# A change to a kernel

A Trainium2 kernel in raw Bass. Each change is traced through the code before it is run; then its result is given, and at the end why.

## The inputs

From the reference program:

~~~python
D_MODEL = 1024
BATCH = 1
SEQ = 256
DEPTH = 1
N_META = 16
BLOCK = 128
PAD_FRONT = BLOCK - N_META
N_HEADS = 8
QK_NOPE = 64
QK_ROPE = 32
V_DIM = 64
Q_LORA = 256
KV_LORA = 128
ROPE_THETA = 10000.0
ATTN_SCALE = (QK_NOPE + QK_ROPE) ** -0.5
ATTN_WIDTH = N_HEADS * V_DIM
CONV_DIM = 512
CONV_GROUPS = 8
CONV_W = 3
MIX_WIDTH = ATTN_WIDTH + CONV_DIM
IN_COLS = Q_LORA + KV_LORA + QK_ROPE + 3 * CONV_DIM
SPLITS = [Q_LORA, Q_LORA + KV_LORA, Q_LORA + KV_LORA + QK_ROPE,
          Q_LORA + KV_LORA + QK_ROPE + CONV_DIM, Q_LORA + KV_LORA + QK_ROPE + 2 * CONV_DIM]
N_GROUPS = 4
EXPERTS_PER_GROUP = 8
N_EXPERTS = N_GROUPS * EXPERTS_PER_GROUP
TOP_K = 2
D_FF = 256
EPS = 1e-6
NEG_INF = -1e30
CHUNK = 64
Q_BLOCK = 128
DA_HEADS = 4
DA_HEAD_DIM = 64
DA_V_DIM = 2 * DA_HEAD_DIM
DA_WIDTH = DA_HEADS * DA_V_DIM
ALIBI_MAX = 8.0
RET_HEADS = 4
RET_QK_DIM = 64
RET_V_DIM = 128
RET_WIDTH = RET_HEADS * RET_V_DIM
MIX_WIDTH_2 = DA_WIDTH + RET_WIDTH
DA_V_COLS = DA_WIDTH
def setup_inputs(seed=0):
    out = dict(first_inputs(seed))
    for name, value in second_inputs(seed + 1).items():
        if name != "x":
            out[name + "_2"] = value
    return out
def setup_inputs(seed=0):
    import zlib
    import numpy as np
    out = dict(_drawn_inputs(seed))
    spreads = {}
    factors = {'b_group_router': 3.972,
     'attn_norm_g_2': 2.908,
     'da_lambda_q2_2': 7.501,
     'da_lambda_k2_2': 5.629,
     'da_subln_g_2': 7.81,
     'ffn_norm_g_2': 3.974,
     'router_group_b_2': 8.0,
     'router_expert_b_2': 8.0,
     'final_norm_g_2': 8.045,
     'da_lambda_q1_2': 8.0}
    for name, (base, spread) in spreads.items():
        noise = np.random.default_rng([zlib.crc32(name.encode()), seed]).standard_normal(out[name].shape)
        drawn = base * np.exp(spread * noise) if base else spread * noise
        out[name] = __import__('jax').numpy.asarray(drawn.astype(out[name].dtype))
    for name, factor in factors.items():
        out[name] = (out[name] * factor).astype(out[name].dtype)
    return out
~~~

## The kernel

This version passes the check below. Parts that the changes do not touch are left out, as marked.

~~~python
from contextlib import ExitStack
import numpy as np
import concourse.bass as bass
from concourse import mybir
ALU = mybir.AluOpType
ACT = mybir.ActivationFunctionType
F32 = mybir.dt.float32
I32 = mybir.dt.int32
F32R = mybir.dt.float32r
AX = mybir.AxisListType.X
P = 128
D = 1024
KC = D // P
TOK = 256
TT = TOK // P
META = 16
COLS = META + TOK
# ... lines 18 to 20 left out
QK = NOPE + ROPE
QL, KVL = 256, 128
# ... lines 23 to 26 left out
DH = 4
# ... lines 28 to 30 left out
LN_GAMMA = [float(np.log1p(-np.exp2(-5.0 - h))) for h in range(DH)]
SLOPES = [float(np.exp2(-8.0 * (h + 1) / DH)) for h in range(DH)]
GROUPS, PER_GROUP, EXPERTS = 4, 8, 32
CAP = 64
SLOTS = 2 * TOK
PAIRS = EXPERTS // 2
MAX_ROUNDS = TOK // CAP
RING = 12
CH = 2048
def stream_of_phase_one(t):
# ... lines 41 to 47 left out
    block(w_in, ZC + CONV, ZC + 2 * CONV)
    out.append((t["w_uq"][0].rearrange("(p c) n -> p c n", c=2), (2, HEADS * QK)))
    out.append((t["w_ukv"][0].rearrange("p (c n) -> p c n", c=1), (1, HEADS * (NOPE + VD))))
    block(w_in, ZC + 2 * CONV, ZC + 3 * CONV)
# ... lines 52 to 60 stand in the diff
    w_out = t["w_out_2"][0].rearrange("(c p) n -> p c n", p=P)
    out = []
    for b in range(6):
        for k in range(0, KC, 4):
            out.append((w_in[:, k:k + 4, 512 * b:512 * b + 512], (4, 512)))
# ... lines 66 to 83 left out
def two_block_kernel(nc, t, out):
    ctx = ExitStack()
    with ctx:
# ... lines 87 to 108 left out
        def ev(name):
            name = SHARED[name][0] if name in SHARED else name
            if name not in events:
                events[name] = ctx.enter_context(nc.semaphore(name))
            return events[name]
        def nth(name, n):
            if (name, n) in LAST_CHUNK:
                return chunk_used, LAST_CHUNK[name, n]
            return ev(name), (SHARED[name][1] if name in SHARED else 0) + n
        ring = sb("ring", [P, RING, CH])
        h = sb("h", [P, TT, D])
        xs = sb("xs", [P, TT, D])
        xT = sb("xT", [P, KC, COLS])
        gain_row = sb("gain_row", [P, D])
        ident = sb("ident", [P, P])
        ones = sb("ones", [P, P])
        before = sb("before", [P, P])
# ... lines 126 to 132 left out
        iota = sb("iota", [P, CAP])
# ... lines 134 to 141 left out
        ps = ctx.enter_context(nc.psum_tensor("ps", [P, 8, 512], F32))
# ... lines 143 to 162 left out
        rstd = tiny(3)
# ... lines 164 to 166 left out
        fine_root = tiny(4)
        fine_r = tiny(2, 2)
# ... lines 169 to 174 left out
        lam_a = tiny(2)
        lam_b = tiny(2)
# ... lines 177 to 203 left out
        with nc.sbuf_tensor("work", [P, 17664], F32) as work:
            pass
        UNDER = 12288
# ... lines 207 to 216 left out
        mix = a(TT, D)
# ... lines 218 to 233 left out
        from_one_i = pr.rearrange("p a b c -> p (a b c)")[:, 0:SLOTS].bitcast(I32)
        m = carve(work)
        xgP = m(KC, SLOTS + CAP)
        xg2 = m(2, KC, P)
        sil = m(512)
# ... lines 239 to 244 stand in the diff
        routed = m(TT, EXPERTS)
        mask1 = m(TT, EXPERTS)
        mask2 = m(TT, EXPERTS)
# ... lines 248 to 260 stand in the diff
        onehot = exact(TT, SLOTS)
        y_high = exact(D, start=0)
        y_low = exact(D)
        scat = exact(TT, P)
        assert UNDER + parts.shape[1] <= 17664
# ... lines 266 to 281 left out
        landed = [ctx.enter_context(nc.semaphore(f"landed{s}")) for s in range(RING)]
        chunk_used = ev("chunk_used")
        phase_one = stream_of_phase_one(t)
# ... lines 285 to 290 left out
        TURN = {"m1": 1, "m2": 2}
        EARLIER = {"m1": 0, "m2": PAIRS}
        n = len(phase_one)
        for cfg, after in zip(moes, (phase_two, [])):
# ... lines 295 to 317 left out
        def _(sp):
            def load(n0, spec, turn, per_turn):
                src, shape = spec
                n_free = n0 - RING + 1
# ... lines 322 to 327 stand in the diff
            for j, spec in enumerate(phase_one):
                load(j, spec, 0, 0)
            for cfg, rest in zip(moes, (phase_two, [])):
                tag = cfg["tag"]
                for p0, turns in LOOPS:
                    if turns == 1:
# ... lines 334 to 340 stand in the diff
                            specs = pair_chunks(cfg["gate"], cfg["up"], cfg["down"], cfg["ff"], i * 2 + (p0 + k))
                            for j, spec in enumerate(specs):
                                load(cfg["base"] + (p0 + k) * cfg["per"] + j, spec, i, 2 * cfg["per"])
                sp.wait_ge(ev("rounds"), TURN[tag])
                extra, earlier_x = extra_rounds(sp, tag)
                with sp.If(extra > 0):
                    with sp.Fori(0, extra) as r:
                        with sp.Fori(0, PAIRS) as q:
                            specs = pair_chunks(cfg["gate"], cfg["up"], cfg["down"], cfg["ff"], q)
                            for j, (src, shape) in enumerate(specs):
                                if j % 2 == 0:
                                    sp.wait_ge(ev(f"{tag}_x_used"), (r * PAIRS + q) * cfg["per"] + j)
                                dst = spare[j % 2][:, 0:shape[0] * shape[1]].rearrange("p (a b) -> p a b", b=shape[1])
                                sp.dma_start(dst, src).then_inc(ev(f"{tag}_x_landed{j % 2}"), 16)
                for j, spec in enumerate(rest):
                    load(cfg["next"] + j, spec, 0, 0)
            for tt in range(TT):
                sp.wait_ge(ev("result"), tt + 1)
                sp.dma_start(out[0, tt * P:(tt + 1) * P, :], xs[:, tt, :]).then_inc(ev("stored"), 16)
            sp.wait_ge(ev("stored"), 16 * TT)
# ... lines 361 to 366 left out
        def _(pool):
            def keep_where(v, op, fill, base, pattern, mult):
                return pool.affine_select(out=v, in_=v, compare_op=op, fill=fill, base=base, pattern=pattern,
                                          channel_multiplier=mult)
            pool.memset(ident[:, :], 0.0).then_inc(ev("g0"), 1)
# ... lines 372 to 375 left out
            keep_where(ident[:, :], ALU.not_equal, 1.0, 0, [[-1, P]], 1).then_inc(ev("tables_ready"), 1)
            keep_where(before[:, :], ALU.is_ge, 0.0, -1, [[1, P]], -1).then_inc(ev("tables_ready"), 1)
            keep_where(mask, ALU.is_ge, NEG, META + P, [[-1, COLS]], 1).then_inc(ev("tables_ready"), 1)
            pool.iota(iota_i[:, :], pattern=[[1, CAP]], base=0, channel_multiplier=0).then_inc(ev("tables_ready"), 1)
            pool.iota(pos_i[:, 3:4], pattern=[[1, 1]], base=0, channel_multiplier=1).then_inc(ev("tables_ready"), 1)
            pool.iota(from_one_i, pattern=[[1, SLOTS]], base=1, channel_multiplier=0).then_inc(ev("tables_ready"), 1)
# ... lines 382 to 398 left out
            def squares_sum(src, dst, waits, tag, done):
                n = 0 if tag == "conv" else 2 * CC - 2
                for c in range(CC):
# ... lines 402 to 406 left out
                    if c:
                        add = pool.tensor_tensor(dst, dst, sq[:, 2, :], ALU.add)
                        if c == CC - 1:
                            add.then_inc(ev(done), 1)
                            pool.wait_ge(*nth(done, 1))
                        else:
                            add.then_inc(ev("sq_step"), 1)
# ... lines 414 to 434 stand in the diff
                return ev(f"{cfg['tag']}_x_used"), n * cfg["per"] + j
            return chunk_used, n * cfg["per"] + (cfg["base"] + j)
        def moe_scalar(act, cfg):
            tag, ff, per = cfg["tag"], cfg["ff"], cfg["per"]
            gates = KC * ff // CH * 2
# ... lines 440 to 446 left out
            def bring(pair, buf, done):
                for e in range(2):
                    act.activation(xg2[:, buf, :, CAP * e:CAP * e + CAP], xgP[:, :, window(2 * pair + e)], ACT.Copy)\
                        .then_inc(done, 1)
            def pair(n, m, sfx="", bring_next=None):
                if bring_next is not None:
# ... lines 453 to 458 stand in the diff
                act.wait_ge(*products_done(cfg, m, per, sfx))
# ... lines 460 to 466 stand in the diff
                act.wait_ge(ev("xgP_odd"), 4 * turn + 2 * half + 2)
                act.activation(xg2[:, 0, 4 * half:4 * half + 4, CAP:2 * CAP], xgP[:, 4 * half:4 * half + 4, second],
                               ACT.Copy).then_inc(ev("xg"), 1)
# ... lines 470 to 475 stand in the diff
                    for k in range(2):
                        pair(first + p0 + k, p0 + k, "", (p0 + k + 1, (k + 1) % 2) if p0 + k + 1 < PAIRS else None)
                else:
# ... lines 479 to 481 left out
            act.wait_ge(ev("rounds"), TURN[tag])
# ... lines 483 to 490 left out
            act.wait_ge(ev("experts_summed"), earlier_x * 2 + extra * PAIRS + TURN[tag])
        def moe_vector(dve, cfg, chain):
            tag, ff, per = cfg["tag"], cfg["ff"], cfg["per"]
# ... lines 494 to 506 left out
            def take_gathered(f):
                dve.wait_ge(ev("gathered"), KC * (TURN[tag] - 1) + f + 1)
                dve.tensor_scalar(xgP[:, f, 0:SLOTS], ps[:, 4 + f % 4, :], gk[:, cfg["gains"], f:f + 1], None, ALU.mult)\
                    .then_inc(ev("xgP_even"), 1)
            def hidden(n, m, sfx=""):
                dve.wait_ge(ev(f"sil{sfx}"), n + 1)
                dve.wait_ge(*products_done(cfg, m, ups, sfx))
                dve.tensor_tensor(hs[:, 0:ff], sil[:, 0:ff], ps[:, 5, 0:ff], ALU.mult).then_inc(ev(f"h{sfx}"), 1)
# ... lines 515 to 530 left out
            def one_pair(p, n):
                build_weighted(p, n)
                hidden(n, p)
                take_scatter(n)
# ... lines 535 to 540 stand in the diff
            one_pair(0, EARLIER[tag])
            with dve.Fori(1, PAIRS) as p:
                one_pair(p, p + EARLIER[tag])
            dve.wait_ge(ev("rounds"), TURN[tag])
            extra, earlier_x = extra_rounds(dve, tag)
            with dve.If(extra > 0):
                with dve.Fori(0, extra) as r:
                    dve.wait_ge(ev("experts_summed"), r * PAIRS + (earlier_x * 2 + TURN[tag]))
# ... lines 549 to 560 left out
            dve.wait_ge(ev("experts_summed"), earlier_x * 2 + extra * PAIRS + TURN[tag])
        def moe_tensor(pe, cfg):
            tag, ff, per = cfg["tag"], cfg["ff"], cfg["per"]
            fc = ff // P
            rows_ = CH // ff
            turn_ = TURN[tag] - 1
            def gather():
                for f in range(KC):
# ... lines 569 to 575 stand in the diff
                        for tt in range(TT):
                            mm = pe.matmul(ps[:, 4 + f % 4, :], v[:, tt, f::KC].bitcast(F32R),
                                           onehot[:, tt, :].bitcast(F32R), start=(k + tt == 0), stop=(k + tt == 2))
                    mm.then_inc(ev("gathered"), 1)
            def gates_and_ups(get, used, n, odd, first=False, sfx=""):
# ... lines 581 to 583 left out
                for which in range(2):
                    for k0 in range(0, KC, rows_):
# ... lines 586 to 589 left out
                        for k in range(rows_):
                            for e in range(2):
                                slots = xg2[:, odd, k0 + k, CAP * e:CAP * e + CAP]
                                if first and e == 0:
                                    slots = xgP[:, k0 + k, 0:CAP]
                                mm = pe.matmul(ps[CAP * e:CAP * e + CAP, 4 + which, 0:ff], slots, chunks[e][:, k, :],
                                               start=(k0 + k == 0), stop=(k0 + k == KC - 1), skip_group_check=True)
                                if k == rows_ - 1:
# ... lines 598 to 603 stand in the diff
                    tr = pe.transpose(ps[:, 6, c * P:(c + 1) * P], hs[:, c:ff:fc], ident[:, :])
                tr.then_inc(ev(f"hTp{sfx}"), 1)
            def turn_weights(n, sfx=""):
                pe.wait_ge(ev(f"wonehot{sfx}"), n + 1)
                for tt in range(TT):
                    tr = pe.transpose(ps[:, 7, tt * P:(tt + 1) * P], wonehot[:, tt, :], ident[:, :])
                tr.then_inc(ev(f"scatp{sfx}"), 1)
            def down(get, used, j, n, sfx=""):
                pe.wait_ge(ev(f"hT{sfx}"), n + 1)
# ... lines 613 to 636 left out
            def two_pairs(q, q_first, turn, first):
                def getter(odd):
                    n0 = cfg["base"] + (2 * q_first + odd) * per
                    def get(j, shape):
                        views = []
                        for e in range(2):
                            slot, lap = (n0 + j + e) % RING, (n0 + j + e) // RING
                            pe.wait_ge(landed[slot], turn * (16 * (2 * per // RING)) + 16 * (lap + 1))
# ... lines 645 to 647 left out
                for odd in range(2):
                    n = q * 2 + (EARLIER[tag] + odd)
                    first_pair = first and not odd
                    if not first_pair:
# ... lines 652 to 663 stand in the diff
            two_pairs(0, 0, 0, True)
            with pe.Fori(0, PAIRS // 2 - 2) as i:
                two_pairs(i + 1, 1, i, False)
            two_pairs(PAIRS // 2 - 1, PAIRS // 2 - 1, 0, False)
# ... lines 668 to 670 left out
            pe.wait_ge(ev("rounds"), TURN[tag])
            extra, earlier_x = extra_rounds(pe, tag)
            with pe.If(extra > 0):
                with pe.Fori(0, extra) as r:
                    with pe.Fori(0, PAIRS) as q:
                        n = earlier_x * 2 + (r * PAIRS + q)
                        used = ev(f"{tag}_x_used")
                        def get(j, shape):
                            turn = r * PAIRS + q
                            for e in range(2):
                                pe.wait_ge(ev(f"{tag}_x_landed{e}"), (turn * (per // 2) + (j // 2 + 1)) * 16)
# ... lines 682 to 690 left out
        def route(dve, tag, chain):
            A = lg[:, :, 0:GROUPS]
            E = lg[:, :, GROUPS:36]
            def over(v, n):
                return v.unsqueeze(2).broadcast_to([P, TT, n])
            def first_of(values, top, hit, ids, lowest, mask_out, n):
                chain(dve.tensor_tensor(hit, values, over(top, n), ALU.is_ge))
                chain(dve.scalar_tensor_tensor(hit, hit, -64.0, ids, ALU.mult, ALU.add))
                chain(dve.tensor_reduce(lowest, hit, AX, ALU.min))
                chain(dve.tensor_tensor(mask_out, hit, over(lowest, n), ALU.is_equal))
            ids4 = iota[:, 0:GROUPS].unsqueeze(1).broadcast_to([P, TT, GROUPS])
            ids32 = iota[:, 0:EXPERTS].unsqueeze(1).broadcast_to([P, TT, EXPERTS])
            chain(dve.memset(first_slot[:, 0:1], 0.0))
            dve.wait_ge(ev("router_pe"), 3 * TURN[tag] - 1)
            chain(dve.tensor_copy(lg, ps[:, 7, 0:72].rearrange("p (t e) -> p t e", t=TT)))
            chain(dve.tensor_reduce(r_gmax, A, AX, ALU.max))
            dve.tensor_tensor(r_gd, A, over(r_gmax, GROUPS), ALU.subtract).then_inc(ev("router_diff"), 1)
            first_of(A, r_gmax, r_geq, ids4, r_gi, r_gm, GROUPS)
            chain(dve.tensor_scalar(r_pen, r_gm, 1.0, 1e30, ALU.subtract, ALU.mult))
            def grouped(v):
                return v.rearrange("p t (g e) -> p t g e", g=GROUPS)
            def per_group(v):
                return v.unsqueeze(3).broadcast_to([P, TT, GROUPS, PER_GROUP])
            chain(dve.tensor_tensor(grouped(em), grouped(E), per_group(r_gm), ALU.mult))
            chain(dve.tensor_tensor(grouped(em), grouped(em), per_group(r_pen), ALU.add))
            chain(dve.tensor_reduce(r_m1, em, AX, ALU.max))
            first_of(em, r_m1, e_t, ids32, r_i1, mask1, EXPERTS)
            chain(dve.scalar_tensor_tensor(em, mask1, -2e30, em, ALU.mult, ALU.add))
            chain(dve.tensor_reduce(r_m2, em, AX, ALU.max))
            dve.tensor_tensor(r_dd, r_m2, r_m1, ALU.subtract).then_inc(ev("router_diff"), 1)
            first_of(em, r_m2, e_t, ids32, r_i2, mask2, EXPERTS)
            dve.tensor_tensor(routed, mask1, mask2, ALU.add).then_inc(ev("routed"), 1)
        def weigh_experts(dve, tag, chain):
            def over(v, n):
                return v.unsqueeze(2).broadcast_to([P, TT, n])
            dve.wait_ge(ev("router_exp"), 2 * TURN[tag] - 1)
            chain(dve.tensor_reduce(r_gsum, r_ge, AX, ALU.add))
            chain(dve.reciprocal(r_gw, r_gsum))
            dve.wait_ge(ev("router_exp"), 2 * TURN[tag])
            chain(dve.tensor_scalar(r_e1, r_e, 1.0, None, ALU.add))
            chain(dve.reciprocal(r_w1, r_e1))
            chain(dve.tensor_tensor(r_w1, r_w1, r_gw, ALU.mult))
            chain(dve.tensor_tensor(r_w2, r_w1, r_e, ALU.mult))
            chain(dve.tensor_tensor(comb, mask1, over(r_w1, EXPERTS), ALU.mult))
            chain(dve.tensor_tensor(e_t, mask2, over(r_w2, EXPERTS), ALU.mult))
            chain(dve.tensor_tensor(comb, comb, e_t, ALU.add))
        def place(dve, tag, chain):
            dve.wait_ge(ev("router_pe"), 3 * TURN[tag])
            pos = ps[:, 7, 128:192].rearrange("p (t e) -> p t e", t=TT)
            chain(dve.tensor_tensor_scan(first_slot[:, 1:EXPERTS + 1], ones[:, 0:EXPERTS], ps[:, 7, 192:224], 0.0,
                                         ALU.mult, ALU.add))
            first = first_slot[:, 0:EXPERTS].unsqueeze(1).broadcast_to([P, TT, EXPERTS])
            chain(dve.scalar_tensor_tensor(slot_of, pos, 1.0, first, ALU.add, ALU.add))
            chain(dve.tensor_tensor(slot_of, slot_of, routed, ALU.mult))
            for tt in range(TT):
                chain(dve.max(top8[:, tt, :], slot_of[:, tt, :]))
            for tt in range(TT):
                chain(dve.tensor_scalar(onehot[:, tt, :].bitcast(F32R), from_one[:, :], top8[:, tt, 0:1], None,
                                        ALU.is_equal))
                dve.scalar_tensor_tensor(onehot[:, tt, :].bitcast(F32R), from_one[:, :], top8[:, tt, 1:2],
                                         onehot[:, tt, :], ALU.is_equal, ALU.add).then_inc(ev("onehot"), 1)
# ... lines 752 to 761 stand in the diff
            chain(dve.tensor_reduce(rnd[:, 3:4], rnd[:, 0:3], AX, ALU.add))
            dve.tensor_copy(rounds_i[:, TURN[tag] - 1:TURN[tag]], rnd[:, 3:4]).then_inc(ev("rounds"), 1)
        def route_scalar(act, tag):
            act.wait_ge(ev("router_pe"), 3 * TURN[tag] - 2)
            act.activation(lgT[0:36, :], ps[0:36, 6, 0:TOK], ACT.Identity, bias=br[:, :]).then_inc(ev("lgT"), 1)
            act.wait_ge(ev("router_diff"), 2 * TURN[tag] - 1)
            act.activation(r_ge, r_gd, ACT.Exp).then_inc(ev("router_exp"), 1)
            act.wait_ge(ev("router_diff"), 2 * TURN[tag])
            act.activation(r_e, r_dd, ACT.Exp).then_inc(ev("router_exp"), 1)
        def logits(pe, tag, tt):
            pe.wait_ge(ev("wr"), 32 * TURN[tag])
# ... lines 773 to 775 left out
            if tt:
                mm.then_inc(ev("router_pe"), 1)
        def turn_logits(pe, tag):
            pe.wait_ge(ev("lgT"), TURN[tag])
            for tt in range(TT):
                tr = pe.transpose(ps[:, 7, 36 * tt:36 * tt + 36], lgT[0:36, tt * P:(tt + 1) * P], ident[0:36, 0:36])
            tr.then_inc(ev("router_pe"), 1)
        def positions_of(pe, tag):
            pe.wait_ge(ev("routed"), TURN[tag])
            r0, r1 = routed[:, 0, :], routed[:, 1, :]
            pe.matmul(ps[:, 7, 128:160], before[:, :], r0, start=True, stop=True)
            pe.matmul(ps[:, 7, 160:192], before[:, :], r1, start=True, stop=False)
            pe.matmul(ps[:, 7, 160:192], ones[:, :], r0, start=False, stop=True)
            pe.matmul(ps[:, 7, 192:224], ones[:, :], r0, start=True, stop=False)
            pe.matmul(ps[:, 7, 192:224], ones[:, :], r1, start=False, stop=True).then_inc(ev("router_pe"), 1)
# ... lines 791 to 797 left out
        TURN_BANKS = {"n1": (2, 3, 4, 5), "n2": (4, 5, 6, 7), "n3": (5, 6, 7, 0)}
        def mean_square(act, tag, tt, src, junk, wait, parts=P):
# ... lines 800 to 805 left out
        def one_over(dve, tag, tt, chain, parts=P):
            dve.wait_ge(ev("root"), nth_row(tag, tt))
            chain(dve.reciprocal(rstd[0:parts, tt:tt + 1], root[0:parts, tt:tt + 1]))
# ... lines 809 to 827 left out
        def turn_tokens(pe, tag, tt):
            pe.wait_ge(ev("xs_ready"), STAGES_XS[tag] + tt + 1)
            for k in range(KC):
                tr = pe.transpose(ps[:, TURN_BANKS[tag][2 * tt + k // 4], k % 4 * P:(k % 4 + 1) * P], xs[:, tt, k::KC],
# ... lines 832 to 834 left out
        def take_turned(dve, tag, g, tt):
            for b in range(2 - tt):
                dve.wait_ge(ev("turned"), STAGES_TURNED[tag] + 2 * tt + b + 1)
                dve.tensor_tensor(xT[:, 4 * b:4 * b + 4, META + tt * P:META + (tt + 1) * P],
                                  ps[:, TURN_BANKS[tag][2 * tt + b], :].rearrange("p (k t) -> p k t", k=4),
                                  gk[:, g, 4 * b:4 * b + 4].unsqueeze(2).broadcast_to([P, 4, P]), ALU.mult)\
                    .then_inc(ev("xT_vector"), 1)
        def take_last_turned(act, tag, g):
            act.wait_ge(ev("turned"), STAGES_TURNED[tag] + 4)
            for k in range(4, KC):
                act.activation(xT[:, k, META + P:COLS], ps[:, TURN_BANKS[tag][3], (k - 4) * P:(k - 3) * P], ACT.Copy,
                               scale=gk[:, g, k:k + 1]).then_inc(ev("xT_scalar"), 1)
# ... lines 847 to 857 left out
        def _(act):
# ... lines 859 to 890 left out
            act.activation(kT[NOPE:QK, :, :], ps[0:ROPE, 1, 0:COLS].unsqueeze(1).broadcast_to([ROPE, HEADS, COLS]),
                           ACT.Copy).then_inc(ev("kr_ready"), 1)
# ... lines 893 to 915 left out
            for g in range(4):
# ... lines 917 to 921 left out
                act.activation(u[:, g, 0:TOK], conv[:, g, :], ACT.Copy, scale=cols[:, 16 + g:17 + g])\
                    .then_inc(ev("convG_ready"), 1)
            act.wait_ge(ev("attnT_raw"), 2)
# ... lines 925 to 930 stand in the diff
            act.wait_ge(*nth("pcp", 2))
            for tt in range(TT):
                for half in range(2):
                    act.activation(mix[:, tt, 512 * half:512 * half + 512], ps[:, 2 + 2 * tt + half, :],
                                   ACT.Copy, scale=fine_r[:, 0, tt:tt + 1]).then_inc(ev("mixc"), 1)
            for tt in range(TT):
                mean_square(act, "o1", tt, mix[:, tt, :], xs[:, tt, :], (ev("mixa"), tt + 1))
                mean_square(act, "n1", tt, h[:, tt, :], xs[:, tt, :], nth("mixed1", tt + 1))
            act.wait_ge(ev("params_in"), 144)
            act.dma_start(gain_row[:, :], t["post_ffn_norm"].broadcast_to([P, D])).then_inc(ev("gain_row"), 16)
# ... lines 941 to 956 stand in the diff
            for tt in range(TT):
                mean_square(act, "o2", tt, ps[:, 2 * tt:2 * tt + 2, :], xs[:, tt, :].rearrange("p (a b) -> p a b", a=2),
                            (ev("experts_summed"), 1))
            for tt in range(TT):
                mean_square(act, "n2", tt, h[:, tt, :], xs[:, tt, :], nth("h_two", tt + 1))
            act.wait_ge(*nth("h_two", TT))
            act.dma_start(gain_row[:, :], t["final_norm_g_2"].rearrange("(a n) -> a n", a=1).broadcast_to([P, D]))\
                .then_inc(ev("gain_row"), 16)
            take_last_turned(act, "n2", 2)
            for c in range(DH):
                act.wait_ge(*nth("kdp", c + 1))
                act.activation(kdT[:, c, :], ps[:, 4 + c, 0:TOK], ACT.Copy).then_inc(ev("kd_ready"), 1)
            for tt in range(TT):
                act.wait_ge(*nth("vdp", tt + 1))
                act.activation(vda[:, tt, :], ps[:, tt, :], ACT.Copy).then_inc(ev("vd_ready"), 1)
# ... lines 972 to 977 left out
            for c in range(4):
                act.wait_ge(*nth("rp", c + 1))
                act.activation(rT[:, c, :], ps[:, c, 0:TOK], ACT.Copy).then_inc(ev("r_ready"), 1)
            exps2(1, sd1)
            for tt in range(TT):
                act.wait_ge(*nth("vrp", tt + 1))
                act.activation(vr[:, tt, :], ps[:, 4 + tt, :], ACT.Copy).then_inc(ev("vr_ready"), 1)
# ... lines 985 to 989 left out
            for tt in range(TT):
                for kind, bank in ((0, 1 + 2 * tt), (1, 2 + 2 * tt)):
# ... lines 992 to 998 left out
                    act.activation(hroot[:, tt, 4 * kind:4 * kind + 4], hss[:, tt, 4 * kind:4 * kind + 4], ACT.Sqrt,
                                   bias=eps).then_inc(ev("hroot"), 1)
# ... lines 1001 to 1020 left out
        def _(dve):
            count = [0]
            def chain(ins):
                count[0] += 1
                ins.then_inc(ev("vector_chain"), 1)
                dve.wait_ge(ev("vector_chain"), count[0])
# ... lines 1027 to 1033 left out
                dve.tensor_scalar(xs[:, tt, :], h[:, tt, :], rstd[:, tt:tt + 1], None, ALU.mult).then_inc(ev("xs_ready"), 1)
            one_over(dve, "n0", 2, chain, META)
            dve.tensor_scalar(metan, meta, rstd[0:META, 2:3], None, ALU.mult).then_inc(ev("xs_ready"), 1)
# ... lines 1037 to 1129 left out
            for g in range(4):
# ... lines 1131 to 1141 left out
                dve.tensor_copy(pT[0:META, 1 + tt, :, :] if tt == 0 else pT[0:META, 2, :, :],
                                ps[0:META, 2:6, COLS:COLS + P]).then_inc(ev("pT_ready"), 1)
                dve.wait_ge(*nth("gbp", g + 1))
                dve.tensor_tensor(conv[:, g, :], ps[:, 0, 0:TOK], conv[:, g, :], ALU.mult).then_inc(ev("conv_ready"), 1)
                if g % 2:
# ... lines 1147 to 1173 stand in the diff
            chain(dve.tensor_copy(decay[:, 0, P:TOK], dist[:, P:TOK]))
            chain(dve.scalar_tensor_tensor(dist[:, P:TOK], decay[:, 0, P:TOK], -1.0, decay[:, 0, P:TOK], ALU.mult, ALU.max))
            chain(dve.memset(dist[0:64, P + 64:TOK], 1e33))
            for hh in range(DH):
                chain(dve.tensor_scalar(bias[:, hh, :], dist, -SLOPES[hh], None, ALU.mult))
            dve.tensor_copy(rnd[:, 0:1], eps).then_inc(ev("dist_ready"), 1)
            dve.wait_ge(*nth("lag_i_ready", 1))
            dve.tensor_copy(dist, dist_i).then_inc(ev("lag_ready"), 1)
            dve.wait_ge(ev("lams_in"), 64)
            chain(dve.tensor_tensor(lams[:, 0:2, :], lams[:, 0:2, :], lams[:, 2:4, :], ALU.mult))
# ... lines 1184 to 1195 stand in the diff
                one_over(dve, "o2", tt, chain)
                chain(dve.scalar_tensor_tensor(xs[:, tt, :].rearrange("p (a b) -> p a b", a=2), ps[:, 2 * tt:2 * tt + 2, :],
                                               rstd[:, tt:tt + 1], gain_row[:, :].rearrange("p (a b) -> p a b", a=2),
                                               ALU.mult, ALU.mult))
                dve.tensor_tensor(h[:, tt, :], h[:, tt, :], xs[:, tt, :], ALU.add).then_inc(ev("h_two"), 1)
            for tt in range(TT):
                one_over(dve, "n2", tt, chain)
                dve.tensor_scalar(xs[:, tt, :], h[:, tt, :], rstd[:, tt:tt + 1], None, ALU.mult).then_inc(ev("xs_ready"), 1)
# ... lines 1204 to 1209 left out
            for mp in range(2):
                dve.scalar_tensor_tensor(sd0[:, 4 * mp:4 * mp + 4, :], ps[:, 2 + mp, :].rearrange("p (h k) -> p h k", h=DH),
                                         DD ** -0.5, bias[:, :, P:TOK], ALU.mult, ALU.add).then_inc(ev("biased0"), 1)
# ... lines 1213 to 1215 left out
            for mp in range(2):
                dve.scalar_tensor_tensor(sd1[:, 4 * mp:4 * mp + 4, :],
                                         ps[:, 4 + 2 * mp:6 + 2 * mp, :].rearrange("p a (h k) -> p (a h) k", h=2),
                                         DD ** -0.5, bias, ALU.mult, ALU.add).then_inc(ev("biased1"), 1)
# ... lines 1220 to 1261 left out
                dve.tensor_scalar(xs[:, tt, :], h[:, tt, :], rstd[:, tt:tt + 1], None, ALU.mult).then_inc(ev("xs_ready"), 1)
# ... lines 1263 to 1275 left out
        def _(pe):
            def chunk(n, spec):
                pe.wait_ge(landed[n % RING], 16 * (n // RING + 1))
                return chunk_view(n % RING, spec[1])
# ... lines 1280 to 1310 left out
            for c in range(2):
                for tt in range(TT):
                    tr = pe.transpose(ps[:, 7, c * TOK + tt * P:c * TOK + (tt + 1) * P], zq[:, tt, c:QL:2], ident[:, :])
# ... lines 1314 to 1351 left out
            for j, bank in enumerate((5, 2, 3, 4)):
# ... lines 1353 to 1355 left out
                for hh in range(4):
                    tr = pe.transpose(ps[0:QK, bank, hh * P:(hh + 1) * P], qs[:, tt, h0 + hh, :], ident[:, :])
# ... lines 1358 to 1370 left out
            def weigh_values(g):
# ... lines 1372 to 1378 left out
                for lo, n_, bank, _ in blocks:
                    for hh in range(4):
                        dst = ps[0:n_, 2 + hh, COLS:COLS + P] if bank is None else ps[0:n_, bank, hh * P:(hh + 1) * P]
                        tr = pe.transpose(dst, pr[:, g % 2, hh, lo:lo + n_], ident[:, :])
# ... lines 1383 to 1408 left out
            def project(n, lhs, out_bank, done, total, before_tile=None):
                for tt in range(TT):
                    if before_tile:
                        before_tile(tt)
                    for j in range(total // 2):
# ... lines 1414 to 1419 left out
                        if tt:
                            mm.then_inc(chunk_used, 1)
# ... lines 1422 to 1428 left out
            pe.wait_ge(ev("attnT_raw"), 2)
# ... lines 1430 to 1433 left out
            mm.then_inc(ev("fine_ms"), 1)
            pe.wait_ge(ev("attnG_ready"), 4)
            pe.wait_ge(ev("fine_root"), 1)
            project(12, gc, lambda tt, half: [6, 7, 0, 1][2 * tt + half], ev("pap"), 4)
            pe.wait_ge(ev("mixc"), 4)
            for tt in range(TT):
                turn_tokens(pe, "n1", tt)
# ... lines 1441 to 1469 stand in the diff
                turn_tokens(pe, "n2", tt)
            turned(pe, "n2", 1)
            base2 = moes[0]["next"]
            def by_token(n, banks, done, wait=None):
                if wait:
                    pe.wait_ge(*wait)
                for tt in range(TT):
                    for j in range(2):
# ... lines 1478 to 1481 left out
                        if tt:
                            mm.then_inc(chunk_used, 1)
# ... lines 1484 to 1505 left out
            for j in range(3):
                pe.wait_ge(ev("a_ready"), 1 + (j > 0))
                pe.wait_ge(*nth("r_ready", 4))
                for hh in range(DH):
                    src = sd0[:, hh, :] if j == 0 else sd1[:, hh, (j - 1) * P:j * P]
                    tr = pe.transpose(ps[:, j, hh * P:(hh + 1) * P], src, ident[:, :])
# ... lines 1512 to 1538 left out
            def turn_heads(tt):
                if tt:
                    pe.wait_ge(*nth("gr_ready", 2))
                for kind in range(2):
# ... lines 1543 to 1545 left out
                    for c in range(DH):
                        tr = pe.transpose(ps[:, 5 + j if j < 3 else 0, c * P:(c + 1) * P], src[:, tt, c * P:(c + 1) * P],
# ... lines 1548 to 1582 left out
~~~

## The check

Each version is built for the chip and then run in the instruction-level simulator with its race detector on. The run must end, and the outputs must be finite and agree with the reference within bounds. A version can fail by a data race, a semaphore race, a deadlock, NaN or inf, wrong values, a read of memory that it has not written, or a refusal by the build. The simulator fills memory that was never written with NaN and refuses most reads of bytes that still belong to an earlier tile.

## Change 1, to the kernel above

~~~diff
--- before.py
+++ after.py
@@ -52,9 +52,6 @@
     block(w_in, ZC, ZC + CONV)
     for c in (4, 6, 0, 2):
         out.append((w_out[:, c:c + 2, :], (2, D)))
-    for name in ("w_sh_gate", "w_sh_up"):
-        out.append((t[name][0].rearrange("(p c) n -> p c n", c=KC), (KC, 256)))
-    out.append((t["w_sh_down"][0].rearrange("(p c) n -> p c n", c=2), (2, D)))
     return out
 def stream_of_phase_two(t):
     w_in = t["w_in_2"][0].rearrange("(p c) n -> p c n", c=KC)
@@ -239,6 +236,8 @@
         hs = m(512)
         hT = m(4, P)
         y = m(D)
+        bias = m(DH, TOK, start=9344)
+        decay = m(DH, TOK)
         wonehot = m(TT, P)
         comb = m(TT, EXPERTS)
         posm = m(TT, EXPERTS)
@@ -248,13 +247,14 @@
         em = m(TT, EXPERTS)
         e_t = m(TT, EXPERTS)
         slot_of = m(TT, EXPERTS)
-        bias = m(DH, TOK)
-        decay = m(DH, TOK)
-        dist = m(TOK)
-        assert 4608 + 2048 + 1536 + 1024 + 256 + 8 * 64 + 2048 + 256 <= UNDER
+        assert 9344 + 2048 + 256 + 8 * 64 <= UNDER
         lg = m(TT, 36, start=KC * (SLOTS + CAP))
         lgT = m(TOK)
         dist_i = y[:, 0:TOK].bitcast(I32)
+        dist = y[:, TOK:2 * TOK]
+        shared_in = work[:, 512:512 + 2 * CH].rearrange("p (w k n) -> p w k n", w=2, k=KC)
+        shared_hs = y[:, 0:512].rearrange("p (t n) -> p t n", t=TT)
+        shared_hT = y[:, 512:1024].rearrange("p (j s) -> p j s", s=P)
         exact = carve(parts)
         xs_high = exact(TT, D)
         xs_low = exact(TT, D)
@@ -322,6 +322,16 @@
                 if not isinstance(turn, int) or n_free + turn * per_turn > 0:
                     sp.wait_ge(chunk_used, turn * per_turn + n_free)
                 sp.dma_start(chunk_view(n0 % RING, shape), src).then_inc(landed[n0 % RING], 16)
+            def load_shared(n):
+                if n == RING + 12:
+                    sp.wait_ge(ev("fine_ms"), 1)
+                    for w, name in enumerate(("w_sh_gate", "w_sh_up")):
+                        sp.dma_start(shared_in[:, w, :, :], t[name][0].rearrange("(p c) n -> p c n", c=KC))\
+                            .then_inc(ev("shared_in"), 16)
+            def load_shared_down():
+                sp.wait_ge(ev("xs_low"), TT)
+                sp.dma_start(xs[:, :, :], t["w_sh_down"][0].rearrange("(p c) n -> p c n", c=2))\
+                    .then_inc(ev("shared_down_in"), 16)
             for tt in range(TT):
                 sp.dma_start(h[:, tt, :], t["x"][0, tt * P:(tt + 1) * P, :]).then_inc(ev(f"x_in{tt}"), 16)
             sp.dma_start(meta, t["meta_tokens"][:, :]).then_inc(ev("meta_in"), 16)
@@ -334,7 +344,11 @@
                         for k in range(2):
                             specs = pair_chunks(cfg["gate"], cfg["up"], cfg["down"], cfg["ff"], p0 + k)
                             for j, spec in enumerate(specs):
+                                if tag == "m1":
+                                    load_shared(cfg["base"] + (p0 + k) * cfg["per"] + j)
                                 load(cfg["base"] + (p0 + k) * cfg["per"] + j, spec, 0, 0)
+                        if tag == "m1" and p0 == 0:
+                            load_shared_down()
                         continue
                     with sp.Fori(0, turns) as i:
                         for k in range(2):
@@ -414,21 +428,21 @@
                             n += 1
                             pool.wait_ge(ev("sq_step"), n)
             squares_sum(conv, sq[:, 0, :], [(ev("conv_ready"), c + 1) for c in range(CC)], "conv", "conv_sq_ready")
+            pool.wait_ge(ev("attnT_raw"), TT)
+            pool.iota(dist_i, pattern=[[-1, TOK]], base=P, channel_multiplier=1).then_inc(ev("dist_i_ready"), 1)
             squares_sum(attnT, sq[:, 1, :], [(ev("attnT_raw"), TT)] * CC, "attn", "attn_sq_ready")
+            pool.wait_ge(ev("dist_ready"), 1)
+            pool.iota(dist_i, pattern=[[1, TOK]], base=0, channel_multiplier=-1).then_inc(ev("lag_i_ready"), 1)
+            pool.wait_ge(ev("decay_raw"), DH)
+            keep_where(decay, ALU.is_ge, 0.0, 0, [[0, DH], [1, TOK]], -1).then_inc(ev("decay_ready"), 1)
             def split_tokens(tag):
                 for tt in range(TT):
-                    pool.wait_ge(ev("xs_ready"), {"m1": 4, "m2": 8}[tag] + tt)
+                    pool.wait_ge(ev("xs_ready"), {"m1": 5, "m2": 9}[tag])
                     pool.tensor_copy(xs_high[:, tt, :].bitcast(F32R), xs[:, tt, :]).then_inc(ev("xs_high"), 1)
                     pool.wait_ge(ev("xs_high"), 2 * TURN[tag] - 1 + tt)
                     pool.tensor_tensor(xs_low[:, tt, :].bitcast(F32R), xs[:, tt, :], xs_high[:, tt, :], ALU.subtract)\
                         .then_inc(ev("xs_low"), 1)
-            pool.wait_ge(*nth("mixed1", TT))
-            pool.iota(dist_i, pattern=[[-1, TOK]], base=P, channel_multiplier=1).then_inc(ev("dist_i_ready"), 1)
             split_tokens("m1")
-            pool.wait_ge(ev("dist_ready"), 1)
-            pool.iota(dist_i, pattern=[[1, TOK]], base=0, channel_multiplier=-1).then_inc(ev("lag_i_ready"), 1)
-            pool.wait_ge(ev("decay_raw"), DH)
-            keep_where(decay, ALU.is_ge, 0.0, 0, [[0, DH], [1, TOK]], -1).then_inc(ev("decay_ready"), 1)
             split_tokens("m2")
         def products_done(cfg, n, j, sfx=""):
             if sfx:
@@ -453,6 +467,10 @@
                     bring(*bring_next, ev("xg"))
                 act.wait_ge(*products_done(cfg, m, gates, sfx))
                 act.activation(sil[:, 0:ff], ps[:, 4, 0:ff], ACT.Silu).then_inc(ev(f"sil{sfx}"), 1)
+                if tag == "m1" and isinstance(n, int) and n == 0:
+                    act.wait_ge(ev("sh_hTp"), 1)
+                    act.activation(shared_hT, ps[:, 7, :].rearrange("p (j s) -> p j s", s=P), ACT.Copy)\
+                        .then_inc(ev("sh_hT"), 1)
                 act.wait_ge(ev(f"hTp{sfx}"), n + 1)
                 act.activation(hT[:, 0:ff // P, :], ps[:, 6, 0:ff].rearrange("p (c s) -> p c s", s=P), ACT.Copy)\
                     .then_inc(ev(f"hT{sfx}"), 1)
@@ -460,7 +478,7 @@
                 act.activation(y[:, 512:1024], ps[:, 7, :], ACT.Copy, scale=slot_weight).then_inc(ev(f"y1{sfx}"), 1)
             take_gathered(1)
             take_gathered(3)
-            act.wait_ge(ev("placed"), 5 * TURN[tag])
+            act.wait_ge(ev("placed"), 5 * TURN[tag] - 1)
             second = window(1)
             for half in range(2):
                 act.wait_ge(ev("xgP_even"), 4 * turn + 2 * half + 2)
@@ -470,6 +488,7 @@
                 if half == 0:
                     take_gathered(5)
                     take_gathered(7)
+            act.wait_ge(ev("placed"), 5 * TURN[tag])
             first = EARLIER[tag]
             for p0, turns in LOOPS:
                 if turns == 1:
@@ -535,6 +554,8 @@
                 take_y(n)
             for f in range(0, KC, 2):
                 take_gathered(f)
+                if f == 0:
+                    dve.memset(xgP[:, :, SLOTS:SLOTS + CAP], 0.0).then_inc(ev("placed"), 1)
             if tag == "m2":
                 weigh_experts(dve, tag, chain)
             count_rounds(dve, tag, chain)
@@ -569,7 +590,7 @@
                     if f == 0:
                         pe.wait_ge(ev("onehot"), TT * TURN[tag])
                     if f == 3:
-                        pe.wait_ge(ev("placed"), 5 * TURN[tag])
+                        pe.wait_ge(ev("placed"), 5 * TURN[tag] - 1)
                     if f >= 4:
                         pe.wait_ge(ev("xgP_odd" if f % 2 else "xgP_even"), 4 * turn_ + (f - 4) // 2 + 1)
                     for k, v in enumerate((xs_high, xs_low)):
@@ -598,6 +619,20 @@
                                     mm.then_inc(used, 1)
                         j += 2
                 return j
+            def turn_shared():
+                for tt in range(TT):
+                    for c in range(2):
+                        tr = pe.transpose(ps[:, 7, (2 * tt + c) * P:(2 * tt + c + 1) * P], shared_hs[:, tt, c::2],
+                                          ident[:, :])
+                tr.then_inc(ev("sh_hTp"), 1)
+            def shared_down():
+                pe.wait_ge(ev("shared_down_in"), 16)
+                for tt in range(TT):
+                    for half in range(2):
+                        for c in range(2):
+                            pe.matmul(ps[:, 2 * tt + half, :], shared_hT[:, 2 * tt + c, :],
+                                      xs[:, c, 512 * half:512 * half + 512],
+                                      start=(c == 0), stop=False, skip_group_check=True)
             def turn_hidden(n, sfx=""):
                 pe.wait_ge(ev(f"h{sfx}"), n + 1)
                 for c in range(fc):
@@ -652,12 +687,19 @@
                         done = q * 2 + (EARLIER[tag] + odd - 1)
                     opens = tag == "m2" and first and odd
                     j = gates_and_ups(getter(odd), chunk_used, n, odd, first_pair)
+                    shared = tag == "m1" and first_pair
+                    if shared:
+                        turn_shared()
                     if not first_pair:
                         scatter(done, 0, opens, False)
                     turn_hidden(n)
                     if not first_pair:
                         scatter(done, 1, opens, False)
+                    if shared:
+                        pe.wait_ge(ev("sh_hT"), 1)
                     turn_weights(n)
+                    if shared:
+                        shared_down()
                     down(getter(odd), chunk_used, j, n)
             pe.wait_ge(ev("xs_low"), TT * TURN[tag])
             gather()
@@ -752,10 +794,9 @@
             chain(dve.scalar_tensor_tensor(posm, pos, 1.0, routed, ALU.add, ALU.mult))
             dve.tensor_reduce(r_c, ps[:, 7, 192:224], AX, ALU.max).then_inc(ev("placed"), 1)
             dve.tensor_copy(starts_i[:, :], first_slot[:, 0:EXPERTS]).then_inc(ev("placed"), 1)
-            dve.memset(xgP[:, :, SLOTS:SLOTS + CAP], 0.0).then_inc(ev("placed"), 1)
             dve.tensor_scalar(posm, posm, -1.0, None, ALU.add).then_inc(ev("placed"), 1)
             dve.tensor_copy(slot_no[:, :], iota[:, :]).then_inc(ev("placed"), 1)
-            dve.wait_ge(ev("placed"), 5 * TURN[tag])
+            dve.wait_ge(ev("placed"), 5 * TURN[tag] - 1)
         def count_rounds(dve, tag, chain):
             for k in range(1, MAX_ROUNDS):
                 chain(dve.tensor_scalar(rnd[:, k - 1:k], r_c, float(CAP * k), None, ALU.is_gt))
@@ -925,6 +966,11 @@
             for c in range(CC):
                 act.activation(gc[:, c, 0:TOK], attnT[:, c, :], ACT.Copy, scale=cols[:, 12 + c:13 + c])\
                     .then_inc(ev("attnG_ready"), 1)
+            act.wait_ge(ev("lag_ready"), 1)
+            for hh in range(DH):
+                act.activation(decay[:, hh, :], dist, ACT.Exp, scale=LN_GAMMA[hh]).then_inc(ev("decay_raw"), 1)
+            act.wait_ge(ev("lam_a"), 1)
+            act.activation(lam_b, lam_a, ACT.Exp).then_inc(ev("lam_b"), 1)
             act.wait_ge(ev("fine_ms"), 1)
             act.activation(fine_root, ps[:, 1, 0:4], ACT.Sqrt, bias=eps).then_inc(ev("fine_root"), 1)
             act.wait_ge(ev("fine_r"), 1)
@@ -941,16 +987,9 @@
             take_last_turned(act, "n1", 1)
             act.wait_ge(ev("br"), 32)
             route_scalar(act, "m1")
-            act.wait_ge(ev("lag_ready"), 1)
-            for hh in range(DH):
-                act.activation(decay[:, hh, :], dist, ACT.Exp, scale=LN_GAMMA[hh]).then_inc(ev("decay_raw"), 1)
-            act.wait_ge(ev("lam_a"), 1)
-            act.activation(lam_b, lam_a, ACT.Exp).then_inc(ev("lam_b"), 1)
-            for tt in range(TT):
-                act.wait_ge(chunk_used, 16)
+            for tt in range(TT):
+                act.wait_ge(ev("sh_gates"), tt + 1)
                 act.activation(sil[:, 256 * tt:256 * tt + 256], ps[:, 4 + tt, 0:256], ACT.Silu).then_inc(ev("sh_sil"), 1)
-            act.wait_ge(ev("sh_hTp"), 1)
-            act.activation(hT, ps[:, 6, :].rearrange("p (c s) -> p c s", s=P), ACT.Copy).then_inc(ev("sh_hT"), 1)
             act.wait_ge(ev("router_pe"), 1)
             load_router(act, "router_group_w_2", "router_group_b_2", "router_expert_w_2", "router_expert_b_2")
             moe_scalar(act, moes[0])
@@ -1147,27 +1186,6 @@
                     dve.wait_ge(ev("atp"), tt + 1)
                     dve.tensor_copy(attnT[:, :, tt * P:(tt + 1) * P], ps[:, 1, :].rearrange("p (c t) -> p c t", c=4))\
                         .then_inc(ev("attnT_raw"), 1)
-            dve.wait_ge(ev("fine_root"), 1)
-            dve.reciprocal(fine_r.rearrange("p a b -> p (a b)"), fine_root).then_inc(ev("fine_r"), 1)
-            dve.wait_ge(ev("fine_r"), 1)
-            dve.wait_ge(ev("mixc"), 4)
-            dve.wait_ge(ev("gain_row"), 16)
-            for tt in range(TT):
-                dve.wait_ge(*nth("pap", tt + 1))
-                part = mix[:, tt, :].rearrange("p (a b) -> p a b", a=2)
-                dve.scalar_tensor_tensor(part, ps[:, (6, 0)[tt]:(8, 2)[tt], :], fine_r[:, 1, tt:tt + 1], part,
-                                         ALU.mult, ALU.add).then_inc(ev("mixa"), 1)
-                if tt:
-                    take_turned(dve, "n1", 1, 0)
-                one_over(dve, "o1", tt, chain)
-                chain(dve.scalar_tensor_tensor(mix[:, tt, :], mix[:, tt, :], rstd[:, tt:tt + 1], gain_row[:, :],
-                                               ALU.mult, ALU.mult))
-                dve.tensor_tensor(h[:, tt, :], h[:, tt, :], mix[:, tt, :], ALU.add).then_inc(ev("mixed1"), 1)
-                one_over(dve, "n1", tt, chain)
-                dve.tensor_scalar(xs[:, tt, :], h[:, tt, :], rstd[:, tt:tt + 1], None, ALU.mult).then_inc(ev("xs_ready"), 1)
-            take_turned(dve, "n1", 1, 1)
-            route(dve, "m1", chain)
-            weigh_experts(dve, "m1", chain)
             dve.wait_ge(*nth("dist_i_ready", 1))
             chain(dve.tensor_copy(dist, dist_i))
             chain(dve.tensor_scalar(decay[:, 0, 0:P], dist[:, 0:P], 1.0, None, ALU.mult))
@@ -1184,12 +1202,33 @@
             dve.tensor_reduce(lam_a, lams[:, 0:2, :], AX, ALU.add).then_inc(ev("lam_a"), 1)
             dve.wait_ge(ev("lam_b"), 1)
             chain(dve.scalar_tensor_tensor(lam, lam_b[:, 0:1], LAMBDA_INIT, lam_b[:, 1:2], ALU.add, ALU.subtract))
+            dve.wait_ge(ev("fine_root"), 1)
+            dve.reciprocal(fine_r.rearrange("p a b -> p (a b)"), fine_root).then_inc(ev("fine_r"), 1)
+            dve.wait_ge(ev("fine_r"), 1)
+            dve.wait_ge(ev("mixc"), 4)
+            dve.wait_ge(ev("gain_row"), 16)
+            for tt in range(TT):
+                dve.wait_ge(*nth("pap", tt + 1))
+                part = mix[:, tt, :].rearrange("p (a b) -> p a b", a=2)
+                dve.scalar_tensor_tensor(part, ps[:, (6, 0)[tt]:(8, 2)[tt], :], fine_r[:, 1, tt:tt + 1], part,
+                                         ALU.mult, ALU.add).then_inc(ev("mixa"), 1)
+                if tt:
+                    take_turned(dve, "n1", 1, 0)
+                one_over(dve, "o1", tt, chain)
+                chain(dve.scalar_tensor_tensor(mix[:, tt, :], mix[:, tt, :], rstd[:, tt:tt + 1], gain_row[:, :],
+                                               ALU.mult, ALU.mult))
+                dve.tensor_tensor(h[:, tt, :], h[:, tt, :], mix[:, tt, :], ALU.add).then_inc(ev("mixed1"), 1)
+                one_over(dve, "n1", tt, chain)
+                dve.tensor_scalar(xs[:, tt, :], h[:, tt, :], rstd[:, tt:tt + 1], None, ALU.mult).then_inc(ev("xs_ready"), 1)
+            take_turned(dve, "n1", 1, 1)
+            route(dve, "m1", chain)
+            weigh_experts(dve, "m1", chain)
             for tt in range(TT):
                 dve.wait_ge(ev("sh_sil"), tt + 1)
-                dve.wait_ge(chunk_used, 16)
-                dve.tensor_tensor(hs[:, 256 * tt:256 * tt + 256], sil[:, 256 * tt:256 * tt + 256],
+                dve.tensor_tensor(shared_hs[:, tt, :], sil[:, 256 * tt:256 * tt + 256],
                                   ps[:, 4 + tt, 256:512], ALU.mult).then_inc(ev("sh_h"), 1)
-            place(dve, "m1", chain)
+                if tt == 0:
+                    place(dve, "m1", chain)
             moe_vector(dve, moes[0], chain)
             dve.wait_ge(ev("gain_row"), 32)
             for tt in range(TT):
@@ -1441,29 +1480,17 @@
                 turned(pe, "n1", tt)
                 logits(pe, "m1", tt)
             turn_logits(pe, "m1")
-            for which in range(2):
-                w = chunk(14 + which, phase_one[14 + which])
-                for tt in range(TT):
+            pe.wait_ge(ev("shared_in"), 32)
+            for tt in range(TT):
+                for which in range(2):
                     for k in range(KC):
                         mm = pe.matmul(ps[:, 4 + tt, 256 * which:256 * which + 256],
-                                       xT[:, k, META + tt * P:META + (tt + 1) * P], w[:, k, :],
+                                       xT[:, k, META + tt * P:META + (tt + 1) * P], shared_in[:, which, k, :],
                                        start=(k == 0), stop=(k == KC - 1))
-                mm.then_inc(chunk_used, 1)
-            positions_of(pe, "m1")
+                mm.then_inc(ev("sh_gates"), 1)
+                if tt == 0:
+                    positions_of(pe, "m1")
             pe.wait_ge(ev("sh_h"), 2)
-            for tt in range(TT):
-                for c in range(2):
-                    tr = pe.transpose(ps[:, 6, (2 * tt + c) * P:(2 * tt + c + 1) * P],
-                                      hs[:, 256 * tt + c:256 * tt + 256:2], ident[:, :])
-            tr.then_inc(ev("sh_hTp"), 1)
-            w = chunk(16, phase_one[16])
-            pe.wait_ge(ev("sh_hT"), 1)
-            for tt in range(TT):
-                for half in range(2):
-                    for c in range(2):
-                        mm = pe.matmul(ps[:, 2 * tt + half, :], hT[:, 2 * tt + c, :], w[:, c, 512 * half:512 * half + 512],
-                                       start=(c == 0), stop=False, skip_group_check=True)
-            mm.then_inc(chunk_used, 1)
             moe_tensor(pe, moes[0])
             pe.wait_ge(*nth("h_two", 2))
             for tt in range(TT):
~~~

### Trace

1. Hunks in order.
 - `stream_of_phase_one` loses three shared-expert chunks.
 - `bias`, `decay`, `dist` move in `work`; `shared_in`, `shared_hs`, `shared_hT` are new views.
 - SP gains `load_shared` (semaphore `shared_in`) and `load_shared_down` (into `xs`, semaphore `shared_down_in`).
 - Pool runs both iotas and the decay mask earlier; `split_tokens` waits on `xs_ready` 5 or 9.
 - ACT copies bank 7 into `shared_hT`; `placed` waits become 5T-1 and 5T.
 - DVE moves the `xgP` tail memset behind `take_gathered(0)`.
 - PE gains `turn_shared` and `shared_down` (banks 7 and 0-3); shared gates go to banks 4 and 5 with `sh_gates`.
 - ACT and DVE run the distance, decay and lambda work before the `fine_root` work; `place` follows the first `sh_h`.

2. Space. `xgP` takes 8*576 = 4608 elements, `xg2` ends at 6656, `sil` 7168, `hs` 7680, `hT` 8192, `y` 9216. `bias` is 9344-10368, `decay` ends at 11392, `wonehot` 11648, and eight 64-element tables end at 12160, under 12288. `shared_in` is 512-4608, wholly inside `xgP`. `dist_i` is `y[0:256]`, `dist` is `y[256:512]`. The views fit. Where the first block's `gc`, `u` and `mix` lie is left out, so their overlap with these ranges cannot be judged.

3. Does the ring numbering survive three fewer chunks? The last projection uses chunks 12 and 13, so `base` becomes 14. With ff = 256, per = 2+2+2 = 6, and 2*per equals RING = 12, one lap per turn. The first two pairs load 14..25; slot and lap both come from n0. Load 24 waits for `chunk_used` 13, load 25 for 14. ACT's removed wait on `chunk_used` 16 is replaced by `sh_gates`; DVE's is dropped, and its wait on `sh_sil` covers it. How `LAST_CHUNK` is filled is left out.

4. Does `load_shared` run once and without a cycle? n = 24 occurs at p0 = 0, k = 1, j = 4. SP then waits for `fine_ms`, which PE raises before `project(12, ...)`; chunks 12 and 13 were queued long before. It runs once and can proceed.

5. Can the earlier distance work deadlock? Pool waits for `attnT_raw` 2, writes `dist_i`, sums squares, then waits for `dist_ready`. DVE needs only `dist_i_ready` for that, then `lag_i_ready`. ACT waits for `lag_ready`, raises `decay_raw` 1..4, then `lam_b`; DVE goes on to `fine_root` after `lam_b`. PE's `fine_ms` needs the Pool sum, which comes before the wait on `dist_ready`. No printed cycle; where `lams_in` is issued is left out.

6. Is `dist` overwritten by `shared_hs` too soon? Its last readers are ACT's four Exp instructions, followed in the ACT FIFO by the `lam_b` increment that DVE awaits before any shared work. Closed.

7. Shared gates. PE fills bank 4, raises `sh_gates` 1, writes positions in bank 7, then fills bank 5 and raises 2. ACT reads bank 4 at 1 and bank 5 at 2. DVE multiplies half 0, runs `place` after `router_pe` 3, then half 1. `gather` begins after `sh_h` 2, so banks 4 and 5 are free, and bank 7 is guarded at f == 3 by `placed` 4, after the reduction of 192:224.

8. Can `xgP` overwrite unread `shared_in`? DVE and ACT write `xgP` only after `gathered`, which PE raises behind all gate matmuls; the tail memset follows `take_gathered(0)`. ACT's window copy can touch columns 512-575, but waits for `xgP_even` 2, raised by `take_gathered(2)` behind the memset. The Trainium skill's PSUM page calls the VectorE queue strict FIFO. For turn 2, `placed` is 9, then 10. Closed.

9. `turn_shared` writes bank 7 after the first pair's gates; ACT copies at `sh_hTp` and raises `sh_hT`; PE waits on that before `turn_weights` reuses bank 7. `shared_down` reads `shared_hT` and `xs` after `shared_down_in` 16. ACT's later write of `y[:, 512:1024]` follows `down`, behind `shared_down` on PE. Closed.

10. The destination of the down weights is the whole of `xs`. The lines are `sp.wait_ge(ev("xs_low"), TT)` and then `sp.dma_start(xs[:, :, :], ...)`. Who still reads `xs` then? Pool reads it in `split_tokens`, and PE reads it in `turn_tokens(pe, "n1", tt)` as `xs[:, tt, k::KC]`. Pool's readings are covered by `xs_low` 2.

11. Are PE's readings covered? `xs_ready` counts 3 for n0 and 4, 5 for n1. For tt = 0, DVE runs `take_turned(dve, "n1", 1, 0)`, waiting on `turned` for tt 0, before it raises `xs_ready` 5. Pool waits for 5, so the reads of `xs[:, 0, :]` precede the DMA through DVE and Pool.

12. For tt = 1, PE's eight transposes start only at `xs_ready` 5, the same event that releases Pool. From there Pool does copy and subtract for tt 0, copy and subtract for tt 1, and raises `xs_low` 2. Its printed waits are `xs_ready` 5 and its own `xs_high` 1 and 2, none from PE. Could SP have another wait behind those transposes? Its latest are `fine_ms` 1 and `chunk_used` 14, both raised by PE before `turn_tokens` of n1. `turned`, `router_pe` and `sh_gates` are never awaited on this path.

13. So the DMA write to `xs[:, 1, :]` and PE's eight reads have a common ancestor, `xs_ready` 5, and no edge between them. The Trainium skill's overview says engines run in parallel and synchronise only through semaphores, so Pool's usual slowness is not an ordering. In the old code the down weights went to a ring slot, and no DMA wrote `xs` here.

14. Weighing: the ring, counters, bank 7 handoff and deadlock questions close on printed lines; the first-block layout stays unseen. The missing edge exists on every schedule, though timing would probably keep the values right. The forecast is a data race on `xs[:, 1, :]` between the shared-down load and the n1 transposes.

Verdict before the run: it fails with a data race (chance of passing: 17 in 100).

### Result

The version failed with a data race.

~~~text
RaceCondition: Single-core race (core 0)
WRITE(xs) without proper synchronization with prior op READ(xs) which is PE instruction #339, but this WRITE is only synchronized with PE instructions through #330. The current op is SDMA packets on HWDGE queue of SP (qSPDynamicHW) engines 0,1,2,3,4,5,6,7,8,9,10,11,12,13,14,15 (#31 on engine 0).
Prior Instruction I-3277 :  PE Matmult wait:S[xs_ready]>=5 out=[dt.float32@ps_set+2048:[[4096, 128], [1, 128]]] in=[dt.float32@ident_set:[[128, 128], [1, 128]], dt.float32@xs_set+1024:[[2048, 128], [8, 128]]] start_tensor_calc=True stop_tensor_calc=True is_transpose=True tile_size=(128, 128) tile_position=(0, 0) 
Current Instruction I-99 :  SP DMACopy wait:S[xs_low]>=2 out=[dt.float32@xs_set:[[2048, 128], [1, 2048]]] in=[dt.float32@in_w_sh_down_dram_set:[[2048, 128], [1, 2048]]] queue=qSPDynamicHW mode=Copy oob_is_err=True cce_op=AluOpType.bypass single_packet=False ant_dge_precooked=True  update:S[shared_down_in]+=16
~~~

## Trying a fix

Steps 12 and 13 found this fault. PE instruction #339 is a transpose waiting for `xs_ready` 5, reading `xs` at offset 1024, the tt = 1 half. I-99 is the SP load waiting only for `xs_low` 2, hence ordered behind PE only through #330.

~~~diff
--- before.py
+++ after.py
@@ -331,4 +331,5 @@
             def load_shared_down():
                 sp.wait_ge(ev("xs_low"), TT)
+                sp.wait_ge(ev("router_pe"), 1)
                 sp.dma_start(xs[:, :, :], t["w_sh_down"][0].rearrange("(p c) n -> p c n", c=2))\
                     .then_inc(ev("shared_down_in"), 16)
~~~

PE raises `router_pe` 1 in `logits(pe, "m1", 1)`, behind all n1 transposes, while `xs_low` still covers Pool. All three m1 increments come from PE, so the wait has no semaphore race. They need nothing that SP issues later: the first ring loads and `shared_in` are already queued, so no cycle shows. Faults after this load may have been hidden, in the left-out layout or the shared handoffs, but the printed handoffs close, so passing is likely. Chance of passing: 83 in 100.

The patched version passed the check.

The run confirms that `router_pe` 1 orders the load behind the tile-1 transposes and that no later fault was hidden in the simulator; the patched version was not run on a chip. It cures the fault and keeps the whole change. It gives up overlap of this load with the tile-1 router matmuls. A wait on `turned`, counted as in `take_last_turned`, would sit nearer the last read, but where `STAGES_TURNED` is defined is left out.

## Why change 1 failed

The deciding rule is that engines synchronise only through semaphores; a wait on one reader does not by itself cover another released by the same event. The skill's TensorE page adds that matmuls complete in program order, so an increment behind the transposes covers them. Before the change the weights went to a ring slot guarded by `chunk_used`. The hazard is real on a chip, though bad values depend on timing: not run.

The trace in hindsight. Steps 11 to 13 decided it, and they hold. Their recounts of the waits agree with the message. Step 2 on the first-block layout, step 3 on `LAST_CHUNK` and step 5 on `lams_in` left doubts that rested on left-out lines. The patched version keeps all of that and passed, so the checker found no fault there; this settles those doubts for the simulator only.

To carry over. When a load is given a buffer that an earlier stage used, list every engine that reads or writes it and check that the load is ordered behind each one's last use, by a wait of its own or through a chain of waits on other engines. Here tile 0 had such a chain through DVE and Pool, and tile 1 had none. A semaphore from one reader (here Pool's `xs_low`) does not cover another reader (PE) released by the same event, unless the first reader had waited for the second, itself or through a chain of waits on other engines.
